# A change to a kernel

A Trainium2 kernel in raw Bass. Each change is traced through the code before it is run; then its result is given, and at the end why.

## The inputs

From the reference program:

~~~python
D_MODEL = 1024
BATCH = 1
SEQ = 256
DEPTH = 4
N_MIXERS = 3
RET_HEADS = 4
RET_DK = D_MODEL // RET_HEADS
RET_DV = 2 * RET_DK
RET_CHUNK = 128
GN_EPS = 1e-5
LRU_WIDTH = (5 * D_MODEL) // 4
LRU_BLOCKS = 10
LRU_BLOCK_DIM = LRU_WIDTH // LRU_BLOCKS
CONV_WIDTH = 4
LRU_C = 8.0
MLA_HEADS = 8
MLA_NOPE = 128
MLA_ROPE = 64
MLA_V = 128
MLA_Q_RANK = 384
MLA_KV_RANK = 256
ATTN_BLOCK = 128
D_FF = 4 * D_MODEL
ROPE_BASE = 10000.0
LN_EPS = 1e-5
RMS_EPS = 1e-6
ALPHA = (2.0 * DEPTH) ** 0.25
BETA = (8.0 * DEPTH) ** -0.25
N_RET = (DEPTH + 2) // 3
N_LRU = (DEPTH + 1) // 3
N_MLA = DEPTH // 3
DEPTH_2 = 1
GRID_W = 64
DILATED_GROUPS = ((128, 1), (512, 4), (2048, 16))
N_GROUPS_A = len(DILATED_GROUPS)
HEADS_PER_GROUP_A = 8
HEAD_DIM_A = 64
N_HEADS_A = N_GROUPS_A * HEADS_PER_GROUP_A
GROUP_WIDTH_A = HEADS_PER_GROUP_A * HEAD_DIM_A
A_QKV_WIDTH = 3 * N_HEADS_A * HEAD_DIM_A
BAND_BLK = 64
N_HEADS_B = 8
N_KV_B = 2
GQA_GROUP_B = N_HEADS_B // N_KV_B
HEAD_DIM_B = 128
def setup_inputs(seed=0):
    out = dict(first_inputs(seed))
    for name, value in second_inputs(seed + 1).items():
        if name != "x":
            out[name + "_2"] = value
    return out
def setup_inputs(seed=0):
    import zlib
    import numpy as np
    out = dict(_drawn_inputs(seed))
    spreads = {}
    factors = {'ret_gn_g': 8.0,
     'lru_conv_b': 8.0,
     'lru_b_a': 8.0,
     'lru_b_x': 8.0,
     'mla_q_norm': 8.0,
     'mla_kv_norm': 8.0,
     'mla_w_uq': 3.061,
     'mix_norm_2': 6.994,
     'b_gate_2': 8.0,
     'q_norm_2': 8.0,
     'k_norm_2': 8.0,
     'ffn2_norm_2': 2.87}
    for name, (base, spread) in spreads.items():
        noise = np.random.default_rng([zlib.crc32(name.encode()), seed]).standard_normal(out[name].shape)
        drawn = base * np.exp(spread * noise) if base else spread * noise
        out[name] = __import__('jax').numpy.asarray(drawn.astype(out[name].dtype))
    for name, factor in factors.items():
        out[name] = (out[name] * factor).astype(out[name].dtype)
    return out
~~~

## The kernel

This version passes the check below. Parts that the changes do not touch are left out, as marked.

~~~python
from contextlib import ExitStack
import numpy as np
import concourse.bass as bass
from concourse import mybir
from concourse.alu_op_type import AluOpType as ALU
F32 = mybir.dt.float32
F32R = mybir.dt.float32r
I32 = mybir.dt.int32
ACT = mybir.ActivationFunctionType
AX_X = mybir.AxisListType.X
P = 128
D = 1024
S = 256
TT = S // P
KD = D // P
# ... lines 16 to 30 left out
B_H, B_KV, B_HD = 8, 2, 128
# ... lines 32 to 55 left out
def slab_widths():
    w, first = [], {}
    for layer in range(DEPTH):
# ... lines 59 to 63 left out
        else:
            w += [SLAB, KD * 192, 3 * 768, SLAB, 3 * 768, SLAB, SLAB]
        first["mlp", layer] = len(w)
        w += [SLAB] * (2 * MLP_B)
    for f in range(2):
        first["ffn", f] = len(w)
        w += [SLAB] + [SLAB, 2 * D] * (FFN_B - 1) + [2 * D]
        if f == 0:
            first["hybrid"] = len(w)
            w += [SLAB] * 21
    return w, first
def program(nc, x, positions, slabs, consts, vecs1, vecs2, gains, qk_gain, rel_bias, out):
    WIDTH, FIRST = slab_widths()
# ... lines 77 to 81 left out
    with ctx:
# ... lines 83 to 95 left out
        ht_both = sb("ht_both", [P, KD, 2, S], F32R)
        ht_hi = ht_both[:, :, 0, :]
        ht_lo = ht_both[:, :, 1, :]
# ... lines 99 to 231 left out
        ob_hi = sb("ob_hi", [P, B_H, S], F32R, ar)
        ob_lo = sb("ob_lo", [P, B_H, S], F32R, ar)
# ... lines 234 to 248 left out
        mrg = b_x[:, :, :].rearrange("p t n -> p (t n)")[:, 0:KD * S].rearrange("p (k s) -> p k s", k=KD)
        mrg_t = sb("mrg_t", [P, 2, S], F32, ar)
        off_w(32, ar)
        mrg_hi = sb("mrg_hi", [P, KD, S], F32R, ar)
        mrg_lo = sb("mrg_lo", [P, KD, S], F32R, ar)
# ... lines 254 to 327 left out
        qr_done = sem("qr_done")
        m_max = sem("m_max")
        m_exp = sem("m_exp")
        m_prob = sem("m_prob")
        mo_hi_ready = sem("mo_hi_ready")
        a_max = sem("a_max")
        a_exp = sem("a_exp")
        a_prob = sem("a_prob")
        oa_hi_ready = sem("oa_hi_ready")
        b_squares = sem("b_squares")
        b_ssq = sem("b_ssq")
        b_std = sem("b_std")
        b_roped = sem("b_roped")
        qk_gain_loaded = sem("qk_gain_loaded")
        b_max = sem("b_max")
        b_prob = sem("b_prob")
        ob_hi_ready = sem("ob_hi_ready")
        gate_ready = sem("gate_ready")
        mrg_done = sem("mrg_done")
        mrg_hi_ready = sem("mrg_hi_ready")
        mrg_lo_ready = sem("mrg_lo_ready")
        out_stored = sem("out_stored")
# ... lines 350 to 355 stand in the diff
        turn_of = [0]
        def take(*key, slot=None, times=1):
            if slot is None:
                slot = turn_of[0] % 4
                turn_of[0] += 1
            ticket[key] = (slot, uses[slot])
            uses[slot] += times
        def take_transposes(n, aligned=False, ahead=False):
            if aligned:
                turn_of[0] += -turn_of[0] % 4
            for t in range(TT):
                for half in range(2):
                    take("tr", n, t, half, slot=4 + half if ahead and t == 1 else None)
        take_transposes(0)
        for layer in range(DEPTH):
            if layer % 3 == 0:
                def take_v(hd):
                    for t in range(TT):
                        take("v", layer, hd, t)
                def take_g(hd):
                    for i in range(2):
                        take("g", layer, 2 * hd + i)
# ... lines 378 to 446 left out
                take("mlp", layer, slot, slot=slot, times=MLP_B)
            take_transposes(2 * layer + 2, aligned=layer == DEPTH - 1)
        for slot in range(2):
            take("ffn", 0, slot, slot=slot, times=FFN_B)
        take_transposes(2 * DEPTH + 1)
        for u in range(6):
            take("aq", 0, u)
        for g in range(A_G):
            take("as", 0, g)
        for i in range(2):
            for t in range(TT):
                take("av", i, t)
        for hd in range(A_H):
            if hd + 1 < A_H:
                for g in range(A_G):
                    take("as", hd + 1, g)
            if hd in BESIDE_A:
                take(*BESIDE_A[hd][0])
            for g in range(A_G):
                take("at", hd, g)
            if hd in BESIDE_A:
                take(*BESIDE_A[hd][1])
# ... lines 469 to 491 stand in the diff
        def psum(*key):
            return bank[ticket[key][0]]
        def full(*key):
            slot, n = ticket[key]
            return bank_full[slot], n + 1
        def read(*key):
            slot, n = ticket[key]
            return bank_read[slot], n + 1
        def read_sem(*key):
            return bank_read[ticket[key][0]]
        released = {}
        used_count = 0
        def acc_number(n):
            return n if n < 2 * DEPTH else n - 1
        def ret_slab(layer, name):
            return FIRST["mix", layer] + RET_ORDER.index(name)
        def by_down(slab_list, n):
            nonlocal used_count
            for g in slab_list[:-1]:
                used_count += 1
                released[g] = (slab_used, used_count)
            released[slab_list[-1]] = (acc_full, 2 * acc_number(n) + 2)
        for layer in range(DEPTH):
            g0 = FIRST["mix", layer]
# ... lines 516 to 533 left out
            g0 = FIRST["mlp", layer]
# ... lines 535 to 540 left out
        for f in range(2):
            g0 = FIRST["ffn", f]
# ... lines 543 to 548 left out
        g0 = FIRST["hybrid"]
        for half in range(2):
# ... lines 551 to 555 left out
        for i in range(4):
            released[g0 + 12 + i] = full("gt", 2 * i + 1)
        released[g0 + 16] = full("wa", 3)
        for i in range(2):
            released[g0 + 17 + i] = full("wb", 2 * i + 1)
# ... lines 561 to 570 left out
        for layer in range(DEPTH):
            AFTER_NORM[2 * layer] = FIRST["mlp", layer]
            AFTER_NORM[2 * layer + 1] = FIRST["mix", layer + 1] if layer + 1 < DEPTH else FIRST["ffn", 0]
        AFTER_NORM.update({N_LN: None, N_LN + 1: FIRST["hybrid"], N_LN + 2: FIRST["ffn", 1], N_LN + 3: N_SLABS})
        HALVED = {}
        for f in range(2):
            for b in range(FFN_B):
                HALVED[FIRST["ffn", f] + (0 if b == 0 else 2 * b - 1)] = FFN_B * f + b + 1
        AHEAD = {FIRST["mlp", layer]: layer + 1 for layer in range(DEPTH)}
# ... lines 580 to 582 left out
        for g0, g1 in [(FIRST["mix", layer], FIRST["mlp", layer]) for layer in range(DEPTH)] \
                + [(FIRST["hybrid"], FIRST["ffn", 1])]:
# ... lines 585 to 638 left out
        def _(pool):
# ... lines 640 to 646 left out
            for n in range(N_NORMS):
# ... lines 648 to 687 left out
                ins = nc.gpsimd.tensor_tensor(w_lo[slot][:, 0:half], raw[slot][:, 0:half],
                                              w_hi[slot][:, 0:half].bitcast(F32), ALU.subtract)
# ... lines 690 to 692 left out
                nc.gpsimd.tensor_tensor(w_lo[slot][:, half:], raw[slot][:, half:],
                                        w_hi[slot][:, half:].bitcast(F32), ALU.subtract).then_inc(lo_ready, 1)
        @block.tensor
        def _(pe):
# ... lines 697 to 701 left out
            def pair(ap):
                return ap[:, :].rearrange("p (a s) -> p a s", a=2)
# ... lines 704 to 707 left out
            def need(g):
                pe.wait_ge(lo_ready, g + 1)
# ... lines 710 to 713 left out
            def up_pair(key, g, offsets, kn, kstep, xhi, xlo, i0=0):
                s = g % 2
                wait_free(*key)
                for j, off in enumerate(offsets):
                    for k in range(kn):
                        if xhi is ht_hi:
# ... lines 720 to 724 left out
            def up_one(key, g, j, off, kn, kstep, xhi, xlo):
                s = g % 2
                if j == 0:
                    wait_free(*key)
                for k in range(kn):
                    a = k * kstep + off
                    m = up(psum(*key)[:, j * S:(j + 1) * S], w_hi[s][:, a:a + P], w_lo[s][:, a:a + P],
                           xhi[:, k, :], xlo[:, k, :], k == 0, k == kn - 1)
                if j == 1:
                    m.then_inc(bank_full[ticket[key][0]], 1)
            def tokens(key, g, t, width, kn, kstep, off, xhi, xlo, i0=0):
# ... lines 736 to 739 left out
                for k in range(kn):
                    if xhi is ht_hi:
# ... lines 742 to 822 left out
            def first_hidden_tile(layer, t):
                g = FIRST["mlp", layer]
# ... lines 825 to 827 left out
                for q in range(4):
                    if t == 0:
                        pe.wait_ge(bank_read[q], ticket["mlp", layer, q][1])
                    for k in range(KD):
                        need_ht(k, [t])
                        a = k * 512 + q * P
                        nc.tensor.matmul(pair(bank[q])[:, :, c], w_hi[g % 2][:, a:a + P], ht_both[:, k, :, c],
                                         start=t == 0 and k == 0, stop=False)
            def first_hidden_low(layer):
                g = FIRST["mlp", layer]
                for half in range(2):
                    pe.wait_ge(*((ahead_lo, layer + 1) if half == 0 else (lo_ready, g + 1)))
                    for q in range(4):
                        for k in range(4 * half, 4 * half + 4):
                            a = k * 512 + q * P
                            m = nc.tensor.matmul(bank[q][:, 0:S], w_lo[g % 2][:, a:a + P], ht_hi[:, k, :],
                                                 start=False, stop=k == KD - 1)
# ... lines 845 to 852 left out
            def first_values():
                for q in range(4):
                    if q < 3:
                        pe.wait_ge(quarter_lo, q + 1)
                    else:
                        need(0)
                    for t in range(TT):
# ... lines 860 to 863 left out
                        for k in range(2 * q, 2 * q + 2):
                            need_ht(k, [t])
                            w = slice(k * 512, k * 512 + 512)
                            nc.tensor.matmul(psum(*key)[:, :], ht_hi[:, k, c], w_hi[0][:, w], start=k == 0, stop=False)
                            nc.tensor.matmul(psum(*key)[:, :], ht_hi[:, k, c], w_lo[0][:, w], start=False, stop=False)
                            m = nc.tensor.matmul(psum(*key)[:, :], ht_lo[:, k, c], w_hi[0][:, w], start=False,
                                                 stop=k == KD - 1)
# ... lines 871 to 885 left out
            def retention(layer):
                j = layer // 3
                def slab(name):
                    g = ret_slab(layer, name)
                    need(g)
                    return g
                def gate(hd):
                    g = slab(f"g{hd}")
                    for i in range(2):
                        up_pair(("g", layer, 2 * hd + i), g, (i * 256, i * 256 + P), KD, 512, ht_hi, ht_lo)
                def values(hd):
                    g = slab(f"v{hd}")
                    for t in range(TT):
                        tokens(("v", layer, hd, t), g, t, 512, KD, 512, 0, ht_hi, ht_lo)
# ... lines 900 to 937 left out
                for s in range(4):
                    g = slab("qk"[s // 2] + str(s % 2))
                    for i in range(2):
                        up_pair(("qk", layer, 2 * s + i), g, (i * 256, i * 256 + P), KD, 512, ht_hi, ht_lo)
# ... lines 942 to 967 left out
            def lru(layer):
                g0 = FIRST["mix", layer]
                def branch(s):
                    g = g0 + s + (s > 2)
                    need(g)
                    for i in range(2):
                        up_pair(("lin", 2 * s + i), g, (i * 256, i * 256 + P), KD, 512, ht_hi, ht_lo)
                for s in range(3):
                    branch(s)
                need(g0 + 3)
# ... lines 978 to 989 left out
                def blocks_ready(i):
                    need(g0 + 6 + i)
# ... lines 992 to 1007 left out
            def mla(layer):
                g0 = FIRST["mix", layer]
                def latents(s, t):
                    need(g0 + s)
                    w = 512 if s == 0 else 192
                    tokens(("c", s, t), g0 + s, t, w, KD, w, 0, ht_hi, ht_lo)
# ... lines 1014 to 1028 left out
                def beside(kind, *which):
                    if kind == "qn":
                        i, = which
                        g = g0 + 2 + 2 * (i // 2)
                        need(g)
                        c = i % 2 * 256
                        up_pair(("qn", i), g, (c, c + P), 3, 768, m_chi, m_clo)
                    elif kind == "qr":
                        s, = which
                        need(g0 + 2 + 2 * s)
# ... lines 1039 to 1064 left out
                need(g0 + 3)
# ... lines 1066 to 1118 left out
                def heads_ready(i):
                    need(g0 + 5 + i)
# ... lines 1121 to 1125 left out
            def mlp(layer):
                g0 = FIRST["mlp", layer]
                before = [ticket["mlp", layer, q][1] for q in range(4)]
                par = g0 % 2
                def hidden(b, count, slot):
                    pe.wait_ge(lo_ready, count)
                    for q in range(4):
                        pe.wait_ge(bank_read[q], before[q] + b)
                        for k in range(KD):
# ... lines 1135 to 1138 left out
                            m = nc.tensor.matmul(bank[q][:, 0:S], w_lo[slot][:, a:a + P], ht_hi[:, k, :],
                                                 start=False, stop=k == KD - 1)
                        m.then_inc(bank_full[q], 1)
                def second_hidden():
                    pe.wait_ge(hi_ready, g0 + 2)
                    for q in range(4):
                        pe.wait_ge(bank_read[q], before[q] + 1)
                        for k in range(KD):
# ... lines 1147 to 1150 left out
                    for q in range(4):
                        for k in range(KD):
                            a = k * 512 + q * P
                            m = nc.tensor.matmul(bank[q][:, 0:S], w_lo[1 - par][:, a:a + P], ht_hi[:, k, :],
                                                 start=False, stop=k == KD - 1)
# ... lines 1156 to 1174 left out
            def ffn(f):
                g0 = FIRST["ffn", f]
# ... lines 1177 to 1179 left out
                def hidden(b, count, slot):
                    pe.wait_ge(lo_half, b + (FFN_B * f + 1))
                    for i, n in ((0, n0), (1, n1)):
# ... lines 1183 to 1185 left out
                        for j in range(2):
                            for k in range(KD):
                                need_ht(k)
                                a = i * (SLAB // 2) + k * 256 + j * P
                                m = up(bank[i][:, j * S:(j + 1) * S], w_hi[slot][:, a:a + P],
                                       w_lo[slot][:, a:a + P], ht_hi[:, k, :], ht_lo[:, k, :],
                                       k == 0, k == KD - 1)
# ... lines 1193 to 1211 left out
            def hybrid():
                g0 = FIRST["hybrid"]
                def rows_a(half, u):
                    g = g0 + 5 * half + u // 2
                    need(g)
                    c = u % 2 * 256
                    up_pair(("aq", half, u), g, (c, c + P), KD, 512, ht_hi, ht_lo)
                def values_a(i, t):
                    need(g0 + AV_SLAB[i])
                    tokens(("av", i, t), g0 + AV_SLAB[i], t, 512, KD, 512, 0, ht_hi, ht_lo)
                def rows_b(s, t):
                    need(g0 + 9 + s)
                    tokens(("b", s, t), g0 + 9 + s, t, 512, KD, 512, 0, ht_hi, ht_lo)
                def gates(i):
                    need(g0 + 12 + i // 2)
                    c = i % 2 * 256
                    up_pair(("gt", i), g0 + 12 + i // 2, (c, c + P), KD, 512, ht_hi, ht_lo)
# ... lines 1229 to 1257 left out
                for hd in range(A_H):
# ... lines 1259 to 1262 left out
                    for g in range(A_G):
                        key = ("at", hd, g)
                        wait_free(*key)
                        for kb in range(2):
                            for t in range(TT):
                                o = kb * S + t * P
                                m = nc.tensor.transpose(psum(*key)[:, o:o + P],
                                                        a_p[hd % 2][:, t, g, kb * P:(kb + 1) * P], ident)
                        m.then_inc(bank_full[ticket[key][0]], 1)
                    beside(hd, 1)
                    key = ("ao", hd)
                    wait_free(*key)
                    r = 64 * (hd % 2)
                    if hd == 4:
                        for t in range(TT):
                            pe.wait_ge(*read("av", 2, t))
                    for g in range(A_G):
                        pe.wait_ge(*read("at", hd, g))
                        for kb in range(2):
                            m = nc.tensor.matmul(psum(*key)[r:r + 64, 0:S], a_v[:, kb, g, hd * 64:(hd + 1) * 64],
                                                 a_pt[:, g, kb * S:(kb + 1) * S],
                                                 start=g == 0 and kb == 0, stop=g == A_G - 1 and kb == 1)
# ... lines 1285 to 1291 stand in the diff
                        pe.wait_ge(b_roped, t + 1)
                        for j in range(2):
                            o = j * S + t * P
# ... lines 1295 to 1304 stand in the diff
                                             b_qk[:, B_H + hd // 4, :], start=True, stop=True)
                    m.then_inc(bank_full[ticket[key][0]], 1)
                def branch_a(i):
                    need(g0 + 16)
                    if i == 0:
# ... lines 1310 to 1316 stand in the diff
                    key = ("bp", hd)
                    wait_free(*key)
                    pe.wait_ge(b_prob, hd + 1)
                    for kb in range(2):
                        for t in range(TT):
                            o = kb * S + t * P
# ... lines 1323 to 1335 stand in the diff
                    o = (hd % 2) * S
                    v0 = (B_H + B_KV + hd // 4) * P
                    for kb in range(2):
                        m = nc.tensor.matmul(psum("bo", hd // 2)[:, o:o + S], b_x[:, kb, v0:v0 + P],
# ... lines 1340 to 1347 stand in the diff
                    need(g0 + 17 + s)
                    for i in range(2):
                        up_pair(("wb", 2 * s + i), g0 + 17 + s, (i * 256, i * 256 + P), KD, 512, ob_hi, ob_lo)
                def merged(s):
                    need(g0 + 19 + s)
                    pe.wait_ge(mrg_lo_ready, 2 * s + 2)
                down_end(N_LN + 2, True, slab_used, *((g0 + 19 + s, 4, mrg_hi, mrg_lo, 4 * s, lambda s=s: merged(s))
                                                      for s in range(2)), a_ahead=3, b_ahead=3)
            pe.wait_ge(ident_loaded, 16)
            for t in range(TT):
                pe.wait_ge(x_loaded[t], 16)
                transposes(None, t)
            for layer in range(DEPTH):
                (retention, lru, mla)[layer % 3](layer)
                mlp(layer)
            ffn(0)
            hybrid()
            ffn(1)
        @block.scalar
        def _(act):
            steps = [0]
            split_next = [QUARTERED]
# ... lines 1370 to 1396 left out
            def split_half(half):
                g = split_next[0]
                if half == 0:
                    split_free(g)
                hi_of_half(g, half)
                split_next[0] += half
            def copy_bank(key, dst, width=512):
                act.wait_ge(*full(*key))
                nc.scalar.activation(dst, psum(*key)[:, 0:width], ACT.Copy).then_inc(read_sem(*key), 1)
            def pair(ap):
                return ap[:, :].rearrange("p (a s) -> p a s", a=2)
            def ht_parts(n, tiles=range(TT)):
                for t in tiles:
                    for half in range(2):
                        key = ("tr", n, t, half)
                        act.wait_ge(*full(*key))
                        nc.scalar.activation(ht_hi[:, 4 * half:4 * half + 4, t * P:(t + 1) * P],
# ... lines 1414 to 1448 left out
            def parameters():
                act.wait_ge(set_up, 3)
                act.wait_ge(*full("vec", 0))
                nc.scalar.activation(vec[:, 0:V_ONE], psum("vec", 0)[:, 0:V_ONE], ACT.Copy)\
                    .then_inc(read_sem("vec", 0), 1)
                act.wait_ge(*full("vec", 1))
                nc.scalar.activation(vec[:, V_ONE:V_ONE + V_TWO], psum("vec", 1)[:, 0:V_TWO], ACT.Copy)\
                    .then_inc(read_sem("vec", 1), 1)
                for g in range(A_G):
                    act.wait_ge(*full("bias", g))
                    nc.scalar.activation(brow[:, g, :], psum("bias", g)[0:A_H, :], ACT.Copy)\
                        .then_inc(read_sem("bias", g), 1)
# ... lines 1461 to 1463 left out
            def retention(layer):
                j = layer // 3
                def gate(hd):
                    for i in range(2 * hd, 2 * hd + 2):
                        key = ("g", layer, i)
                        act.wait_ge(*full(*key))
                        nc.scalar.activation(ret_g[:, 2 * i:2 * i + 2, :], pair(psum(*key)), ACT.Silu)\
                            .then_inc(read_sem(*key), 1)
# ... lines 1472 to 1516 left out
            def lru(layer):
                g0 = FIRST["mix", layer]
# ... lines 1519 to 1523 left out
                def gelu(i):
# ... lines 1525 to 1527 left out
                    nc.scalar.activation(lru_gate[:, c:c + 2, :], pair(psum(*key)), ACT.Gelu_apprx_tanh)\
                        .then_inc(read_sem(*key), 1)
                for i in range(5):
                    key = ("lin", i)
                    act.wait_ge(*full(*key))
                    nc.scalar.activation(lru_rec[:, 2 * i:2 * i + 2, 3:S + 3], pair(psum(*key)), ACT.Copy)\
                        .then_inc(read_sem(*key), 1)
# ... lines 1535 to 1539 left out
                split_half(0)
                conv_hi(6)
                conv_hi(7)
                split_half(1)
                conv_hi(8)
                conv_hi(9)
                for n in range(LRU_N):
# ... lines 1547 to 1551 left out
                    ins.then_inc(read_sem(*key), 1)
                    if n in (3, 6):
                        split_half(n // 6)
# ... lines 1555 to 1590 left out
            def mla(layer):
                g0 = FIRST["mix", layer]
# ... lines 1593 to 1643 left out
                for hd in range(MLA_H):
# ... lines 1645 to 1649 left out
                    if hd >= 4:
                        split_half(hd % 2)
                    if hd % 2 == 1:
                        key = ("mo", hd // 2)
                        act.wait_ge(*full(*key))
                        nc.scalar.activation(mo_hi[hd // 4][:, hd % 4 - 1:hd % 4 + 1, :], pair(psum(*key)), ACT.Copy)\
                            .then_inc(mo_hi_ready, 1)
            def mlp(layer):
                g0 = FIRST["mlp", layer]
# ... lines 1659 to 1671 left out
            def ffn(f):
                g0 = FIRST["ffn", f]
                n0 = ticket["ffn", f, 0][1]
                n1 = ticket["ffn", f, 1][1]
                def silu(b):
                    act.wait_ge(bank_full[0], b + (n0 + 1))
                    nc.scalar.activation(ffn_s[:, :, :], pair(bank[0]), ACT.Silu).then_inc(bank_read[0], 1)
# ... lines 1679 to 1694 left out
            def hybrid():
                def rows_a(half, u):
                    key = ("aq", half, u)
                    act.wait_ge(*full(*key))
                    if u < A_G:
                        nc.scalar.activation(a_qk[half][:, 2 * u:2 * u + 2, ::-1], pair(psum(*key)), ACT.Copy,
                                             scale=A_HD ** -0.5).then_inc(read_sem(*key), 1)
                    else:
                        nc.scalar.activation(a_qk[half][:, 2 * u:2 * u + 2, :], pair(psum(*key)), ACT.Copy)\
                            .then_inc(read_sem(*key), 1)
                def values_a(i, t):
# ... lines 1706 to 1708 left out
                    else:
                        act.wait_ge(*full(*key))
                        c = 256 * (i // 2)
                        nc.scalar.activation(a_v[:, t, 0:2, c:c + 256], pair(psum(*key)), ACT.Copy)\
                            .then_inc(read_sem(*key), 1)
                def rows_b(s, t):
                    copy_bank(("b", s, t), b_x[:, t, 512 * s:512 * s + 512])
                def gates(i):
                    key = ("gt", i)
# ... lines 1718 to 1722 left out
                    ins.then_inc(read_sem(*key), 1)
# ... lines 1724 to 1747 left out
                    beside(hd, 0)
                    for g in range(A_G):
                        copy_bank(("at", hd, g), a_pt[:, g, :])
                    if hd > 0:
                        split_one()
                    beside(hd, 1)
                    key = ("ao", hd)
                    r = 64 * (hd % 2)
                    act.wait_ge(*full(*key))
                    nc.scalar.activation(oa_hi[r:r + 64, hd // 2, ::-1], psum(*key)[r:r + 64, 0:S], ACT.Copy)\
                        .then_inc(oa_hi_ready, 1)
                for t in range(TT):
                    for s in range(3):
                        act.wait_ge(*read("b", s, t))
                    nc.scalar.activation((b_t, b_o)[t][:, :, :], b_x[:, t, 0:1280].rearrange("p (h d) -> p h d", h=10),
                                         ACT.Square).then_inc(b_squares, 1)
                for t in range(TT):
                    act.wait_ge(b_ssq, t + 1)
                    nc.scalar.activation(b_ss[:, t, :], b_ss[:, t, :], ACT.Sqrt, bias=eps[:, 1:2], scale=1.0 / B_HD)\
                        .then_inc(b_std, 1)
                for i in range(5):
# ... lines 1769 to 1775 stand in the diff
                    act.wait_ge(b_max, hd + 1)
                    if hd >= 2:
                        act.wait_ge(*full("bp", hd - 2))
                    for t in range(TT):
                        ins = nc.scalar.activation(b_p[hd % 2][:, t, :], psum(*key)[:, t * S:(t + 1) * S], ACT.Exp,
                                                   bias=b_nm[:, hd % 2, t:t + 1], scale=B_SCALE,
                                                   accum_out=b_sum[:, hd % 2, t:t + 1])
                    ins.then_inc(read_sem(*key), 1)
                exps_b(0)
                for hd in range(B_H):
# ... lines 1786 to 1795 stand in the diff
                        nc.scalar.activation(ob_hi[:, hd - 1:hd + 1, :], pair(psum(*key)), ACT.Copy)\
                            .then_inc(ob_hi_ready, 1)
                for branch in range(2):
                    c = slice(KD * branch, KD * branch + KD)
                    for i in range(4 * branch, 4 * branch + 4):
                        act.wait_ge(*read("gt", i))
                    nc.scalar.activation(gate[:, c, :], gate[:, c, :], ACT.Sigmoid).then_inc(gate_ready, 1)
                split_one()
                for s in range(2):
                    for i in range(2):
                        q = 2 * s + i
                        if q == 3:
                            split_one()
                        act.wait_ge(mrg_done, q + 1)
                        nc.scalar.activation(mrg_hi[:, 2 * q:2 * q + 2, :], mrg[:, 2 * q:2 * q + 2, :], ACT.Copy)\
                            .then_inc(mrg_hi_ready, 1)
                    if s == 0:
                        split_one()
            ht_parts(0, [0])
            quarter(0, 0)
            ht_parts(0, [1])
            for q in range(1, 4):
# ... lines 1818 to 1840 left out
            hybrid()
# ... lines 1842 to 1847 left out
        def _(dve):
# ... lines 1849 to 1854 left out
            def split(g, i=0):
# ... lines 1856 to 1858 left out
                if g in AHEAD:
                    dve.wait_ge(hi_ready, g + 1)
                    for half, done in enumerate((ahead_lo, lo_ready)):
                        c = slice(half * SLAB // 2, (half + 1) * SLAB // 2)
                        nc.vector.tensor_tensor(w_lo[slot][:, c], raw[slot][:, c], w_hi[slot][:, c].bitcast(F32),
                                                ALU.subtract).then_inc(done, 1)
                elif g in HALVED:
                    half = SLAB // 2
                    dve.wait_ge(hi_half, i + HALVED[g])
                    nc.vector.tensor_tensor(w_lo[slot][:, 0:half], raw[slot][:, 0:half],
                                            w_hi[slot][:, 0:half].bitcast(F32), ALU.subtract).then_inc(lo_half, 1)
                    dve.wait_ge(hi_ready, i * 2 + (g + 1))
                    nc.vector.tensor_tensor(w_lo[slot][:, half:], raw[slot][:, half:],
                                            w_hi[slot][:, half:].bitcast(F32), ALU.subtract).then_inc(lo_ready, 1)
                elif g in PIPED:
                    for half, (done, n) in enumerate(((piped_half, PIPED[g]), (hi_ready, g + 1))):
                        c = slice(half * SLAB // 2, (half + 1) * SLAB // 2)
                        dve.wait_ge(done, n)
                        ins = nc.vector.tensor_tensor(w_lo[slot][:, c], raw[slot][:, c], w_hi[slot][:, c].bitcast(F32),
                                                      ALU.subtract)
                    ins.then_inc(lo_ready, 1)
                else:
                    dve.wait_ge(hi_ready, i * 2 + (g + 1))
                    nc.vector.tensor_tensor(w_lo[slot][:, 0:w], raw[slot][:, 0:w], w_hi[slot][:, 0:w].bitcast(F32),
                                            ALU.subtract).then_inc(lo_ready, 1)
            def low_half(g, half):
                slot, c = g % 2, slice(half * SLAB // 2, (half + 1) * SLAB // 2)
                ins = nc.vector.tensor_tensor(w_lo[slot][:, c], raw[slot][:, c], w_hi[slot][:, c].bitcast(F32),
                                              ALU.subtract)
# ... lines 1888 to 1894 left out
            def pair(ap):
                return ap[:, :].rearrange("p (a s) -> p a s", a=2)
            def twice(table):
                return table[:, :].unsqueeze(1).to_broadcast([P, 2, S])
            def ht_part(n, t, half):
# ... lines 1900 to 1903 left out
                nc.vector.tensor_tensor(ht_lo[:, c, q], psum(*key)[:, :].rearrange("p (c q) -> p c q", c=4),
                                        ht_hi[:, c, q].bitcast(F32), ALU.subtract).then_inc(read_sem(*key), 1)
# ... lines 1906 to 1909 left out
            def norm_tile(n, t, before=None, early=None):
# ... lines 1911 to 1938 left out
                def centred(c):
                    return nc.vector.scalar_tensor_tensor(h[:, t, c], h[:, t, c], mv[:, t, 0:1], g_tab[:, c],
                                                          ALU.subtract, ALU.mult)
# ... lines 1942 to 1972 left out
            def quarter(g, q):
                slot, c = g % 2, slice(q * QUARTER, (q + 1) * QUARTER)
                dve.wait_ge(*((quarter_hi, 3 * g + q + 1) if q < 3 else (hi_ready, g + 1)))
                nc.vector.tensor_tensor(w_lo[slot][:, c], raw[slot][:, c], w_hi[slot][:, c].bitcast(F32), ALU.subtract)\
# ... lines 1977 to 1992 left out
            def retention(layer):
                j = layer // 3
                g0 = FIRST["mix", layer]
# ... lines 1996 to 1999 left out
                for s in range(4):
                    for i in range(2):
# ... lines 2002 to 2007 left out
                        nc.vector.tensor_tensor(rope_c, pair(psum(*key)), twice(ret_cos), ALU.mult)
                        nc.vector.tensor_tensor(rope_s, pair(psum(*key)), twice(ret_sin), ALU.mult)\
                            .then_inc(read_sem(*key), 1)
                        dve.wait_ge(*read(*key))
                        nc.vector.tensor_tensor(dst[:, hd, 0, :], rope_c[:, 0, :], rope_s[:, 1, :], ALU.subtract)
# ... lines 2013 to 2027 left out
                for hd in range(RET_H):
                    key = ("sc", layer, hd)
                    dve.wait_ge(*full(*key))
                    nc.vector.tensor_tensor(ret_s[:, hd, :], psum(*key)[:, 0:384], decay[:, hd, :], ALU.mult)\
                        .then_inc(read_sem(*key), 1)
                scaled_gate(0)
                def group_norm(hd):
                    for t in range(TT):
# ... lines 2036 to 2043 left out
                        nc.vector.tensor_scalar(ret_y[:, t, :], psum(*key)[:, :], gmv[:, 0:1], grs[:, 0:1],
                                                ALU.subtract, ALU.mult).then_inc(read_sem(*key), 1)
                        dve.wait_ge(*read(*key))
                def gated(hd):
                    for t in range(TT):
# ... lines 2049 to 2052 left out
                        nc.vector.tensor_tensor(ret_t[:, :, :], psum(*key)[:, :].rearrange("p (c q) -> p c q", c=4),
                                                ret_g[:, 4 * hd:4 * hd + 4, q], ALU.mult).then_inc(read_sem(*key), 1)
                        dve.wait_ge(ry_hi_ready, 8 * j + 2 * hd + t + 1)
                        nc.vector.tensor_tensor(ry_lo[hd % 2][:, :, q], ret_t[:, :, :],
                                                ry_hi[hd % 2][:, :, q].bitcast(F32), ALU.subtract)\
# ... lines 2058 to 2075 left out
            def lru(layer):
                g0 = FIRST["mix", layer]
# ... lines 2078 to 2091 left out
                def conv_lo(n):
                    dve.wait_ge(u_hi, n + 1)
                    nc.vector.tensor_tensor(lu_lo[:, n % 6, :], lru_u[:, n, :], lu_hi[:, n % 6, :].bitcast(F32),
                                            ALU.subtract).then_inc(u_lo, 1)
# ... lines 2096 to 2144 left out
                def gated_lo(i):
# ... lines 2146 to 2149 left out
                    nc.vector.tensor_tensor(lu_lo[:, c, :], lru_u[:, a:b, :], lu_hi[:, c, :].bitcast(F32),
                                            ALU.subtract).then_inc(y_lo, 1)
# ... lines 2152 to 2163 left out
            def mla(layer):
                g0 = FIRST["mix", layer]
# ... lines 2166 to 2171 left out
                def latent_chunks(i):
# ... lines 2173 to 2177 left out
                    ins.then_inc(read_sem(*key), 1)
                    dve.wait_ge(*read(*key))
                def latents_lo(i):
                    c = (slice(0, 3), slice(3, 5))[i]
                    dve.wait_ge(c_hi, i + 1)
                    nc.vector.tensor_tensor(m_clo[:, c, :], m_cv[:, c, :], m_chi[:, c, :].bitcast(F32), ALU.subtract)\
# ... lines 2184 to 2197 left out
                nc.vector.tensor_copy(m_x[:, 0, :], psum(*key)[:, 0:S]).then_inc(read_sem(*key), 1)
# ... lines 2199 to 2207 left out
                nc.vector.tensor_tensor(m_xs[:, 0, :], psum(*key)[:, 0:S], mla_sin[:, :], ALU.mult)\
                    .then_inc(read_sem(*key), 1)
# ... lines 2210 to 2216 left out
                def rotated(s):
# ... lines 2218 to 2221 left out
                    nc.vector.tensor_tensor(m_xs[:, :, :], pair(psum(*key)), twice(mla_sin), ALU.mult)\
                        .then_inc(read_sem(*key), 1)
# ... lines 2224 to 2226 left out
                def masked(hd):
# ... lines 2228 to 2232 left out
                    nc.vector.scalar_tensor_tensor(p[:, :], psum(*key)[:, 0:384], MLA_SCALE, causal, ALU.mult, ALU.add)\
                        .then_inc(read_sem(*key), 1)
# ... lines 2235 to 2246 left out
                for hd in range(MLA_H):
# ... lines 2248 to 2254 left out
                    if hd % 2 == 1:
                        key = ("mo", hd // 2)
                        dve.wait_ge(mo_hi_ready, hd // 2 + 1)
                        nc.vector.tensor_tensor(mo_lo[hd // 4][:, hd % 4 - 1:hd % 4 + 1, :], pair(psum(*key)),
                                                mo_hi[hd // 4][:, hd % 4 - 1:hd % 4 + 1, :].bitcast(F32),
                                                ALU.subtract)\
                            .then_inc(read_sem(*key), 1)
            def mlp(layer):
                g0 = FIRST["mlp", layer]
# ... lines 2264 to 2275 left out
                def low(b, slot=0):
                    dve.wait_ge(mid_hi, b + (base + 1))
                    dve.wait_ge(relu_done, b + (base + 1))
                    nc.vector.tensor_tensor(mlp_lo[slot][:, :, :], mlp_sq[:, :, :], mlp_hi[slot][:, :, :].bitcast(F32),
                                            ALU.subtract).then_inc(mid_lo, 1)
# ... lines 2281 to 2298 left out
            def ffn(f):
                g0 = FIRST["ffn", f]
# ... lines 2301 to 2303 left out
                def value(b):
                    dve.wait_ge(bank_full[1], b + (n1 + 1))
                    dve.wait_ge(bank_read[0], b + (n0 + 1))
                    nc.vector.tensor_tensor(ffn_v[:, :, :], pair(bank[1]), ffn_s[:, :, :], ALU.mult)\
                        .then_inc(bank_read[1], 1)
                def low(b, slot=0):
                    dve.wait_ge(ffn_hi_done, b + (base + 1))
                    nc.vector.tensor_tensor(ffn_lo[slot][:, :, :], ffn_v[:, :, :], ffn_hi[slot][:, :, :].bitcast(F32),
                                            ALU.subtract).then_inc(ffn_lo_done, 1)
# ... lines 2313 to 2326 left out
            def hybrid():
                split_one()
                split_one()
                def biased(hd):
# ... lines 2331 to 2334 left out
                    for g in range(A_G):
# ... lines 2336 to 2339 left out
                        nc.vector.tensor_tensor(p[:, :, g, :], pair(psum(*key)), window, ALU.add)\
                            .then_inc(read_sem(*key), 1)
# ... lines 2342 to 2358 left out
                for hd in range(A_H):
# ... lines 2360 to 2368 left out
                    nc.vector.tensor_tensor(oa_lo[r, hd // 2, ::-1], psum(*key)[r, 0:S],
                                            oa_hi[r, hd // 2, ::-1].bitcast(F32), ALU.subtract)\
                        .then_inc(read_sem(*key), 1)
# ... lines 2372 to 2376 left out
                for t in range(TT):
# ... lines 2378 to 2380 left out
                    for hd in range(10):
                        ins = nc.vector.scalar_tensor_tensor(xs[:, hd, :], xs[:, hd, :], b_rs[:, t, hd:hd + 1],
                                                             b_gain[:, hd // B_H, :], ALU.mult, ALU.mult)
# ... lines 2384 to 2387 left out
                    tt = b_t[:, :, :].rearrange("p h (two f) -> p h two f", two=2)
                    oo = b_o[:, :, :].rearrange("p h (two f) -> p h two f", two=2)
                    nc.vector.tensor_tensor(tt[:, :, 0, :], ev[:, :, 0, :], cos, ALU.mult)
                    nc.vector.tensor_tensor(tt[:, :, 1, :], ev[:, :, 1, :], sin, ALU.mult)
                    nc.vector.tensor_tensor(oo[:, :, 0, :], ev[:, :, 0, :], sin, ALU.mult)
                    link(nc.vector.tensor_tensor(oo[:, :, 1, :], ev[:, :, 1, :], cos, ALU.mult))
                    nc.vector.tensor_tensor(ev[:, :, 0, :], tt[:, :, 0, :], tt[:, :, 1, :], ALU.subtract)
                    nc.vector.tensor_tensor(ev[:, :, 1, :], oo[:, :, 0, :], oo[:, :, 1, :], ALU.add)\
                        .then_inc(b_roped, 1)
                    dve.wait_ge(b_roped, t + 1)
                    if t == 0:
                        split_one()
                def maxima(hd):
                    key = ("bs", hd)
                    dve.wait_ge(*full(*key))
                    link(nc.vector.tensor_reduce(b_nm[:, hd % 2, :], pair(psum(*key)), AX_X, ALU.max, negate=True))
                    nc.vector.tensor_scalar(b_nm[:, hd % 2, :], b_nm[:, hd % 2, :], B_SCALE, None, ALU.mult)\
                        .then_inc(b_max, 1)
                def normed_b(hd):
                    p = b_p[hd % 2]
                    dve.wait_ge(*read("bs", hd))
                    link(nc.vector.reciprocal(b_rec[:, hd % 2, :], b_sum[:, hd % 2, :]))
# ... lines 2410 to 2432 stand in the diff
                    dve.wait_ge(gate_ready, 1)
                    dve.wait_ge(*full(*key))
                    nc.vector.tensor_tensor(mrg[:, 2 * i:2 * i + 2, :], pair(psum(*key)), gate[:, 2 * i:2 * i + 2, :],
                                            ALU.mult).then_inc(read_sem(*key), 1)
                split_one()
                for s in range(2):
                    for i in range(2 * s, 2 * s + 2):
                        key = ("wb", i)
                        c = slice(2 * i, 2 * i + 2)
                        dve.wait_ge(gate_ready, 2)
                        dve.wait_ge(*full(*key))
                        if i > 0:
                            dve.wait_ge(mrg_done, i)
                        nc.vector.tensor_tensor(mrg_t[:, :, :], pair(psum(*key)), gate[:, 8 + 2 * i:8 + 2 * i + 2, :],
                                                ALU.mult).then_inc(read_sem(*key), 1)
                        dve.wait_ge(*read(*key))
                        nc.vector.tensor_tensor(mrg[:, c, :], mrg[:, c, :], mrg_t[:, :, :], ALU.add).then_inc(mrg_done, 1)
                        dve.wait_ge(mrg_hi_ready, i + 1)
                        nc.vector.tensor_tensor(mrg_lo[:, c, :], mrg[:, c, :], mrg_hi[:, c, :].bitcast(F32), ALU.subtract)\
                            .then_inc(mrg_lo_ready, 1)
                    split_one()
            ht_parts(0, [0])
# ... lines 2455 to 2467 left out
            link(nc.vector.tensor_scalar(turn[:, :, :], turn[:, :, :], 12582912.0, 12582912.0, ALU.add, ALU.subtract))
# ... lines 2469 to 2492 left out
            hybrid()
# ... lines 2494 to 2524 left out
    for hd in range(RET_H):
# ... lines 2526 to 2612 left out
~~~

## The check

Each version is built for the chip and then run in the instruction-level simulator with its race detector on. The run must end, and the outputs must be finite and agree with the reference within bounds. A version can fail by a data race, a semaphore race, a deadlock, NaN or inf, wrong values, a read of memory that it has not written, or a refusal by the build. The simulator fills memory that was never written with NaN and refuses most reads of bytes that still belong to an earlier tile.

## Change 1, to the kernel above

~~~diff
--- before.py
+++ after.py
@@ -350,6 +350,7 @@
         BESIDE_A = {hd: [("aq", 1, 2 * hd), ("aq", 1, 2 * hd + 1)] for hd in range(3)}
         BESIDE_A[3] = [("av", 2, t) for t in range(TT)]
         BESIDE_A.update({4 + s: [("b", s, t) for t in range(TT)] for s in range(3)})
+        B_FIRST = (4, 0, 1, 2, 3)
         BESIDE_M = {0: [("qn", 2), ("qr", 1)], 1: [("rot", 2)], 2: [("qn", 3), ("mv", 0, 1)], 3: [("mv", 1, 1)]}
         uses = [0] * 8
         ticket = {}
@@ -469,23 +470,23 @@
             take("ao", hd)
         for i in range(5):
             take("gt", i)
-        for i in range(5):
+        for i in B_FIRST:
             take("bt", i)
         take("bs", 0, slot=0)
+        take("gt", 5, slot=4)
         for hd in range(B_H):
             if hd + 1 < B_H:
                 take("bs", hd + 1, slot=(hd + 1) % 2)
             take("bp", hd, slot=2 + hd % 2)
-            if hd < 6 and hd % 2 == 0:
-                take("gt", 5 + hd // 2, slot=(4, 5, 4)[hd // 2])
-            if hd >= 6:
-                take("wa", hd - 6, slot=(5, 4)[hd - 6])
+            if hd in (1, 3):
+                take("gt", 6 + hd // 2, slot=(5, 4)[hd // 2])
+            if hd >= 5:
+                take("wa", hd - 5, slot=(5, 4, 5)[hd - 5])
             if hd % 2 == 0:
                 take("bo", hd // 2, slot=6 + hd // 2 % 2)
-        for i in range(2, 4):
-            take("wa", i, slot=i - 2)
+        take("wa", 3, slot=0)
         for i in range(4):
-            take("wb", i, slot=(2, 3, 0, 1)[i])
+            take("wb", i, slot=(1, 2, 3, 0)[i])
         take_transposes(2 * DEPTH + 2, aligned=True)
         for slot in range(2):
             take("ffn", 1, slot, slot=slot, times=FFN_B)
@@ -1285,7 +1286,7 @@
                     m.then_inc(bank_full[ticket[key][0]], 1)
                 for i in range(5):
                     gates(i)
-                for i in range(5):
+                for i in B_FIRST:
                     key = ("bt", i)
                     wait_free(*key)
                     for t in range(TT):
@@ -1295,10 +1296,10 @@
                             hd = 2 * i + j
                             m = nc.tensor.transpose(psum(*key)[:, o:o + P], b_x[:, t, hd * P:(hd + 1) * P], ident)
                     m.then_inc(bank_full[ticket[key][0]], 1)
-                for i in range(5):
-                    pe.wait_ge(*read("bt", i))
                 def score_b(hd):
                     key = ("bs", hd)
+                    pe.wait_ge(*read("bt", B_H // 2))
+                    pe.wait_ge(*read("bt", hd // 2))
                     wait_free(*key)
                     for t in range(TT):
                         m = nc.tensor.matmul(psum(*key)[:, t * S:(t + 1) * S], b_qk[:, hd, t * P:(t + 1) * P],
@@ -1310,7 +1311,12 @@
                         for hd in range(A_H):
                             pe.wait_ge(*read("ao", hd))
                     up_pair(("wa", i), g0 + 16, (i * 256, i * 256 + P), 4, D, oa_hi, oa_lo)
+                def gate_column(c):
+                    i, j = 5 + c // 2, c % 2
+                    need(g0 + 12 + i // 2)
+                    up_one(("gt", i), g0 + 12 + i // 2, j, i % 2 * 256 + j * P, KD, 512, ht_hi, ht_lo)
                 score_b(0)
+                gate_column(0)
                 for hd in range(B_H):
                     if hd + 1 < B_H:
                         score_b(hd + 1)
@@ -1323,13 +1329,10 @@
                             m = nc.tensor.transpose(psum(*key)[:, o:o + P],
                                                     b_p[hd % 2][:, t, kb * P:(kb + 1) * P], ident)
                     m.then_inc(bank_full[ticket[key][0]], 1)
-                    if hd < 6:
-                        g = g0 + 12 + (5 + hd // 2) // 2
-                        need(g)
-                        up_one(("gt", 5 + hd // 2), g, hd % 2, (5 + hd // 2) % 2 * 256 + hd % 2 * P, KD, 512,
-                               ht_hi, ht_lo)
+                    if hd < 5:
+                        gate_column(hd + 1)
                     else:
-                        branch_a(hd - 6)
+                        branch_a(hd - 5)
                     if hd % 2 == 0:
                         wait_free("bo", hd // 2)
                     pe.wait_ge(*read("bp", hd))
@@ -1340,8 +1343,7 @@
                                              b_pt[hd % 2][:, kb * S:(kb + 1) * S], start=kb == 0, stop=kb == 1)
                     if hd % 2 == 1:
                         m.then_inc(bank_full[ticket["bo", hd // 2][0]], 1)
-                for i in range(2, 4):
-                    branch_a(i)
+                branch_a(3)
                 for i in range(4):
                     pe.wait_ge(*read("bo", i))
                 for s in range(2):
@@ -1769,7 +1771,7 @@
                     gates(i)
                     if i % 2 == 1:
                         split_one()
-                for i in range(5):
+                for i in B_FIRST:
                     copy_bank(("bt", i), b_qk[:, 2 * i:2 * i + 2, :].rearrange("p a s -> p (a s)"))
                 def exps_b(hd):
                     key = ("bs", hd)
@@ -1786,10 +1788,10 @@
                     if hd + 1 < B_H:
                         exps_b(hd + 1)
                     copy_bank(("bp", hd), b_pt[hd % 2][:, :])
-                    if hd % 4 >= 2:
-                        split_half(hd % 2)
-                    if hd in (1, 3, 5):
+                    if hd in (0, 2, 4):
                         gates(5 + hd // 2)
+                    if hd in (1, 2, 5, 6):
+                        split_half((hd + 1) % 2 if hd < 3 else hd - 5)
                     if hd % 2 == 1:
                         key = ("bo", hd // 2)
                         act.wait_ge(*full(*key))
@@ -2410,23 +2412,25 @@
                     for t in range(TT):
                         ins = nc.vector.tensor_scalar(p[:, t, :], p[:, t, :], b_rec[:, hd % 2, t:t + 1], None, ALU.mult)
                     ins.then_inc(b_prob, 1)
+                def low_b(i):
+                    key = ("bo", i)
+                    dve.wait_ge(ob_hi_ready, i + 1)
+                    nc.vector.tensor_tensor(ob_lo[:, 2 * i:2 * i + 2, :], pair(psum(*key)),
+                                            ob_hi[:, 2 * i:2 * i + 2, :].bitcast(F32), ALU.subtract)\
+                        .then_inc(read_sem(*key), 1)
                 maxima(0)
                 for hd in range(B_H):
                     normed_b(hd)
                     if hd + 1 < B_H:
                         maxima(hd + 1)
-                    if hd in (0, 1, 3, 4):
-                        g = FIRST["hybrid"] + 15 + hd // 3
-                        half = hd - 3 * (hd // 3)
+                    if hd in (2, 4, 6):
+                        low_b(hd // 2 - 1)
+                    if hd in (0, 1, 2, 3):
+                        g, half = FIRST["hybrid"] + 15 + hd // 2, hd % 2
                         dve.wait_ge(*((piped_half, PIPED[g]) if half == 0 else (hi_ready, g + 1)))
                         low_half(g, half)
                         split_next[0] += half
-                    if hd % 2 == 1:
-                        key = ("bo", hd // 2)
-                        dve.wait_ge(ob_hi_ready, hd // 2 + 1)
-                        nc.vector.tensor_tensor(ob_lo[:, hd - 1:hd + 1, :], pair(psum(*key)),
-                                                ob_hi[:, hd - 1:hd + 1, :].bitcast(F32), ALU.subtract)\
-                            .then_inc(read_sem(*key), 1)
+                low_b(B_H // 2 - 1)
                 split_one()
                 for i in range(4):
                     key = ("wa", i)
~~~

### Trace

1. The diff, hunk by hunk.
 - `B_FIRST = (4, 0, 1, 2, 3)`: a new order constant.
 - Tickets: "bt" follows B_FIRST. "gt" 5 moves ahead of the loop on slot 4. "gt" 6 and 7 are taken at hd 1 and 3 (slots 5, 4). "wa" 0, 1, 2 are taken at hd 5, 6, 7 (slots 5, 4, 5), "wa" 3 on slot 0, and "wb" on 1, 2, 3, 0.
 - PE: "bt" order; the five up-front waits become two inside `score_b`; `gate_column` is added, running one column ahead of the loop; `branch_a(hd - 5)` runs at hd 5 to 7 and `branch_a(3)` after.
 - ACT: "bt" copies in B_FIRST order; `gates(5..7)` at hd 0, 2, 4; `split_half` at hd 1, 2, 5, 6.
 - DVE: `low_b` runs at hd 2, 4, 6 and after the loop; `low_half` runs at hd 0 to 3.

2. Does a score read `b_qk` before it is copied? `score_b(0)` reads rows 0 and 8, `score_b(7)` rows 7 and 9. ACT writes rows 2i and 2i+1 from "bt" i, so these come from "bt" 4 with "bt" 0 or 3. `pe.wait_ge(*read("bt", B_H // 2))` names 4, and `read("bt", hd // 2)` names 0 or 3. Every row read has a wait on its own copy.

3. Do tickets and issue order agree for "bt"? The take loop, PE and ACT all run 4, 0, 1, 2, 3. The fifth transpose set shares a rotating bank with the first, and ACT drains 4 first. No cycle there.

4. Gate columns. `gate_column(c)` gives i = 5, 5, 6, 6, 7, 7 and j = 0, 1, 0, 1, 0, 1. Column 0 is before the loop; columns 1 to 5 are at hd 0 to 4. `up_one` waits at j == 0 and increments `bank_full` at j == 1. So "gt" 5 fills at hd 0, "gt" 6 at hd 2, "gt" 7 at hd 4, and ACT's `gates` sit at those same hd after `copy_bank(("bp", hd), ...)`. Slot 4 goes to "gt" 7 at hd 3, after ACT read "gt" 5 at hd 0. This matches.

5. Is slab +15 low in time for column 2 at PE hd 1? DVE does half 1 at hd 1 after `maxima(2)`, which needs "bs" 2 full. PE issues `score_b(2)` at hd 1 before `gate_column(2)`. DVE can finish; no cycle.

6. Slabs +16 and +17 on ACT. At hd 1 and 2 the halves are (1+1)%2 = 0 and (2+1)%2 = 1; at hd 5 and 6 they are 0 and 1. Slab +14 is released by "gt" 5 full (PE hd 0), slab +15 by "gt" 7 full (PE hd 4). Both come before the ACT turns that need them. DVE takes g = +16 at hd 2 and 3, halves 0 and 1, and `need(g0 + 16)` comes at PE hd 5. The body of `split_free` is left out; the printed release points fit.

7. "bo" banks are 6, 7, 6, 7. "bo" 2 at PE hd 4 needs `low_b(0)`, which DVE runs at hd 2 once `ob_hi_ready` is 1 (ACT hd 1, after PE's bo matmul of hd 1). "bo" 3 at PE hd 6 needs `low_b(1)`, DVE hd 4, `ob_hi_ready` 2 from ACT hd 3. DVE hd 4 needs only `maxima(5)` from PE hd 4. Both resolve.

8. `mrg` overlays `b_x`, and "wa" 2 now fills before the last "bo" matmul. Could DVE's write to `mrg` rows 4 and 5 hit the values that matmul reads (v0 = 1280 at kb 0, inside row 5)? DVE first runs `low_b(3)`, waiting for `ob_hi_ready` 4, which ACT sets only after "bo" 3 is full. The overwrite is ordered.

9. "wa" banks. Slot 5 sequence: "gt" 6, "wa" 0, "wa" 2. Slot 4: "gt" 5, "gt" 7, "wa" 1. `(5, 4, 5)[hd - 5]` at hd 7 gives slot 5 again. Let "gt" 6 hold use n on slot 5; "wa" 0 holds n+1 and "wa" 2 holds n+2. At PE hd 5, `branch_a(0)` needs `bank_read[5]` at n+1, supplied by ACT's `gates(6)` at hd 2. At hd 6, `branch_a(1)` on slot 4 needs "gt" 7 read, ACT hd 4. Both pass. In the version before the change, "wa" 2 and 3 used slots 0 and 1, so no "wa" waited on another.

10. Who reads "wa" 0 before PE hd 7? `branch_a(2)` calls `up_pair(("wa", i), ...)`, which begins with `wait_free(*key)`. That body is left out, but the printed equivalent `pe.wait_ge(bank_read[q], ticket["mlp", layer, q][1])` shows the count: `bank_read[5]` must reach n+2, the read of "wa" 0. The only reader is DVE's `mrg` multiply with `.then_inc(read_sem(*key), 1)`, in the `for i in range(4)` after the head loop.

11. Can DVE get there first? Before that multiply DVE runs `low_b(B_H // 2 - 1)`, that is `dve.wait_ge(ob_hi_ready, 4)`. The fourth increment is ACT's at hd 7, after `act.wait_ge(*full("bo", 3))` by key ("bo", 3). `bank_full[7]` for it is incremented by the hd 7 "bo" matmul, which PE issues after `branch_a(2)` in the same trip. PE matmuls start and complete in program order, and the wait blocks that queue.

12. Is there another way out? The `mrg` multiply also has `dve.wait_ge(gate_ready, 1)`, and ACT's first Sigmoid is after its own head loop, hence again behind "bo" 3 full. Two chains close the same loop: PE at "wa" 2 waits for DVE's read of "wa" 0; DVE and ACT wait for "bo" 3; "bo" 3 waits behind "wa" 2 on PE.

13. The later places: "wa" 3 on slot 0 follows "bs" 6, read at ACT's `exps_b(6)`; "wb" 0 on slot 1 follows "bs" 7; "wb" 1 and 2 follow "bp" 6 and 7; "wb" 3 on slot 0 follows "wa" 3, read by DVE's fourth multiply. These have readers free to run, but are never reached.

14. Weighing: the "bt" waits, gate columns, slab halves and the `mrg` overlay all close. The bank 5 reuse at hd 7 depends on no timing, so every schedule stops in the last head of the second attention, before any output is stored. The forecast is a deadlock.

Verdict before the run: it deadlocks (chance of passing: 3 in 100).

### Result

The version deadlocked.

~~~text
DeadlockException: Deadlock detected!
simulate(): machine quiescent with 44 timeline(s) still parked — deadlock:
  core 0 I-11265: parked on SemWait { wait: SyncWait { sync_type: semaphore, id: 125, ant_name: Some("bank_full7"), wait_mode: sem_ge_imm, wait_value: Some(4), wait_reg: None }, receive_overhead_ns: 8 }
  core 0 I-13554: parked on SemWait { wait: SyncWait { sync_type: semaphore, id: 206, ant_name: Some("ob_hi_ready"), wait_mode: sem_ge_imm, wait_value: Some(4), wait_reg: None }, receive_overhead_ns: 7 }
  core 0 I-13751: parked on SemWait { wait: SyncWait { sync_type: semaphore, id: 116, ant_name: Some("lo_ready"), wait_mode: sem_ge_reg, wait_value: None, wait_reg: Some("SP_tmp_263") }, receive_overhead_ns: 0 }
  core 0 I-402: parked on SemWait { wait: SyncWait { sync_type: semaphore, id: 116, ant_name: Some("lo_ready"), wait_mode: sem_ge_imm, wait_value: Some(155), wait_reg: None }, receive_overhead_ns: 8 }
  core 0 I-9101: parked on SemWait { wait: SyncWait { sync_type: semaphore, id: 131, ant_name: Some("bank_read5"), wait_mode: sem_ge_imm, wait_value: Some(8), wait_reg: None }, receive_overhead_ns: 29 }
[cut]
~~~

## Trying a fix

Steps 9 to 12 found this: `bank_read5` at 8 is PE's wait for "wa" 2, `ob_hi_ready` at 4 DVE's in `low_b(3)`, `bank_full7` at 4 ACT's for "bo" 3. "wa" 2 needs a bank read by then; bank 0, after "bs" 6, is one.

~~~diff
--- before.py
+++ after.py
@@ -482,5 +482,5 @@
                 take("gt", 6 + hd // 2, slot=(5, 4)[hd // 2])
             if hd >= 5:
-                take("wa", hd - 5, slot=(5, 4, 5)[hd - 5])
+                take("wa", hd - 5, slot=(5, 4, 0)[hd - 5])
             if hd % 2 == 0:
                 take("bo", hd // 2, slot=6 + hd // 2 % 2)
~~~

At PE hd 7 "wa" 2 waits only for `exps_b(6)`, which ACT runs at hd 5, so "bo" 3 can fill. "wa" 3 now follows "wa" 2 on bank 0, but PE issues it after "bo" 3, and DVE reads "wa" 0 to 2 without it. "wb" 3 still follows "wa" 3. The remaining risk is a second fault in the slab halves or the tail, which the stopped run never reached. Chance of passing: 88 in 100.

The patched version passed the check.

The run confirms that moving "wa" 2 off bank 5 cures the deadlock, though not on a chip. The new slot was not tested apart from change 1's other hunks. "waits only for `exps_b(6)`" is too narrow: `branch_a` also has `need(g0 + 16)`, already met by `branch_a(0)` at hd 5. The words "which the stopped run never reached" hold for the tail alone: ACT, parked on "bo" 3, and DVE, parked in `low_b(3)`, were already past the slab halves of the head loop. That bank 5's wait is PE's rests on the left-out `wait_free`, and the counts 8 and 4 include earlier uses of banks 5 and 7 that are left out. "wa" 3 now waits for "wa" 2's read; bank 1 after "bs" 7 would free it, but "wb" 0 holds that bank next.

## Why change 1 failed

The rule comes from the code: a wait blocks the later work on its own queue, so a bank must not wait for a reader that itself needs that later work. Before the change `take("wa", i, slot=i - 2)` and a branch loop after the heads protected these lines.

A chip would hang too, because the semaphore waits are unsatisfiable; the Trainium skill's page "Debugging Trainium Hangs" names that cause (not run).

The trace in hindsight. The forecast was right, and steps 9 to 12 decided it.

Step 8 has a false number: "v0 = 1280 at kb 0". The last "bo" matmul is hd 7, so v0 = (8 + 2 + 1) × 128 = 1408. That is still inside `mrg` row 5 (1280 to 1535), so its ordering argument stands.

Steps 6 and 10 lean on the left-out bodies of `split_free` and `wait_free`. The parked `bank_read5` wait supports the second reading. The patched version keeps the "bt", gate-column and slab-half edits, and its pass supports closing them.

To carry over. When a change reassigns PSUM banks or moves a fill earlier on PE, find each bank's previous holder and the instruction that reads it. Then check that no wait ahead of that read needs PE work issued after the new fill.
